# A change to a kernel

A Trainium2 kernel in raw Bass. Each change is traced through the code before it is run; then its result is given, and at the end why.

## The inputs

From the reference program:

~~~python
D_MODEL = 1024
BATCH = 1
SEQ = 512
DEPTH = 1
HEAD_DIM = 64
DIL_GROUPS = ((128, 1), (512, 4), (2048, 16))
DIL_HEADS_PER_GROUP = 4
N_DIL_HEADS = DIL_HEADS_PER_GROUP * len(DIL_GROUPS)
N_SB_HEADS = 8
DIL_WIDTH = N_DIL_HEADS * HEAD_DIM
DIL_OUT_WIDTH = DIL_HEADS_PER_GROUP * HEAD_DIM
SB_WIDTH = N_SB_HEADS * HEAD_DIM
D_FF = 4 * D_MODEL
BLOCK = 128
RMS_EPS = 1e-6
NEG_INF = -1e30
IN_COLS = 3 * DIL_WIDTH + 3 * SB_WIDTH + 2 * D_MODEL
SPLITS = (DIL_WIDTH, 2 * DIL_WIDTH, 3 * DIL_WIDTH,
          3 * DIL_WIDTH + SB_WIDTH, 3 * DIL_WIDTH + 2 * SB_WIDTH, 3 * DIL_WIDTH + 3 * SB_WIDTH,
          3 * DIL_WIDTH + 3 * SB_WIDTH + D_MODEL)
CHUNK = 64
N_META = 16
EPS = 1e-6
POOL_WIDTH = 512
POOL_GROUPS = 4
POOL_GROUP_DIM = POOL_WIDTH // POOL_GROUPS
POOL_WINDOWS = (2, 4, 8, 16)
GLA_HEADS = 4
GLA_DK = 64
GLA_DV = 128
GLA_KEY = GLA_HEADS * GLA_DK
GLA_VAL = GLA_HEADS * GLA_DV
GLA_GATE_RANK = 16
GLA_TAU = 16.0
D_FF_2 = 4 * D_MODEL
def setup_inputs(seed=0):
    out = dict(first_inputs(seed))
    for name, value in second_inputs(seed + 1).items():
        if name != "x":
            out[name + "_2"] = value
    return out
def setup_inputs(seed=0):
    import zlib
    import numpy as np
    out = dict(_drawn_inputs(seed))
    spreads = {}
    factors = {'norm_mix_g': 4.122,
     'b_gate': 8.0,
     'b_gate_2': 3.797,
     'gla_norm_2': 4.107,
     'norm_mlp_g': 4.287}
    for name, (base, spread) in spreads.items():
        noise = np.random.default_rng([zlib.crc32(name.encode()), seed]).standard_normal(out[name].shape)
        drawn = base * np.exp(spread * noise) if base else spread * noise
        out[name] = __import__('jax').numpy.asarray(drawn.astype(out[name].dtype))
    for name, factor in factors.items():
        out[name] = (out[name] * factor).astype(out[name].dtype)
    return out
~~~

## The kernel

This version passes the check below. Parts that the changes do not touch are left out, as marked.

~~~python
from contextlib import ExitStack
import concourse.bass as bass
from concourse import mybir
F32 = mybir.dt.float32
F32R = mybir.dt.float32r
I32 = mybir.dt.int32
BF16 = mybir.dt.bfloat16
U32 = mybir.dt.uint32
ALU = mybir.AluOpType
ACT = mybir.ActivationFunctionType
AX_X = mybir.AxisListType.X
P = 128
DM = 1024
KT = DM // P
S1 = 512
# ... lines 16 to 21 left out
D_FF = 4 * DM
CHUNKS = D_FF // DM
NEG = -1.0e30
EPS = 1.0e-6
# ... lines 26 to 38 left out
T_QKV_A, T_GATE_A, T_QKV_B, T_GATE_B, T_UP_A, T_UP_B, T_OUT, T_MLP = 0, 18, 26, 38, 46, 54, 62, 70
T2 = T_MLP + 16 * CHUNKS
T2_K, T2_LR, T2_Q, T2_A, T2_V, T2_R, T2_PM, T2_GY = (
    T2, T2 + 2, T2 + 3, T2 + 5, T2 + 9, T2 + 13, T2 + 17, T2 + 18)
T2_GB = T2_GY + 16
# ... lines 44 to 49 left out
N2_POOL, N2_PM, N2_O, N2_M, N2_FFN = N2_MIX + 8, N2_MIX + 12, N2_MIX + 16, N2_MIX + 20, N2_MIX + 28
N2_HID = N2_FFN + 8
def staged(n):
    return n + 1 - sum(KT for n0 in (N_MIX, N_MLP, N2_MIX, N2_FFN) if n0 < n)
def make_loads():
    loads, t = [], 0
    def add(name, at, kt, slabs):
# ... lines 57 to 59 left out
    def wide(name, base, tiles, kt=KT):
        n = 2 * KT // kt
        for i in range(0, tiles, n):
            add(name, base + i * P, kt, n)
# ... lines 64 to 66 left out
    wide("w_in", 3 * DIL_W + 3 * SB_W + DM, 8)
# ... lines 68 to 72 left out
    for c in range(CHUNKS):
        wide("mlp_in", c * DM, 8)
        for i in range(4):
            add("mlp_out", (c, i), KT, 2)
    assert t == T2
    wide("w_in_2", 768, 2)
    add("w_in_2", 2048, KT, 1)
# ... lines 80 to 83 left out
    add("pool_mix", 0, 4, 1)
    for i in range(0, 8, 2):
        add("w_in_2", 2064 + i * P, KT, 2)
        add("pool_out", i * P, 4, 2)
    wide("w_in_2", 2064 + DM, 8)
    wide("gla_out", 0, 8, 4)
    wide("w_out_2", 0, 8)
    assert t == T2_MLP
    second_mlp = len(loads)
    for c in range(CHUNKS):
        wide("mlp_in_2", c * DM, 8)
        for i in range(4):
            add("mlp_out_2", (c, i), KT, 2)
    return loads, first_mlp, second_mlp
def make_between():
    between = {t: [] for t in range(T2, T2_MLP)}
    between[T2_LR + 1] += [("gate_up",)]
# ... lines 101 to 107 stand in the diff
        if y < units:
            between[t] += [("unit_d", y)]
        if 0 <= y - 1 < units:
            between[t] += [("unit_qk", y - 1)]
        if 0 <= y - 2 < units:
            between[t] += [("unit_mm", y - 2)]
        t += 1
        if t == T2_PM:
            t += 1
    assert t <= T2_GY + 8
    between[T2_GY + 7] += [("kv", 0)]
    between[T2_GY + 8] += [("kv", 1)]
    for j in range(2):
        t = T2_GY + 11 + 4 * j
        between[t] += [("o_mm", j)]
        between[t + 1] += [("o_sq", j)]
        between[t + 2] += [("o_scale", j)]
        between[t + 3] += [("o_norm", 2 * j)]
        between[t + 5] += [("o_norm", 2 * j + 1)]
    return between
def build(nc, d):
    loads, first_mlp, second_mlp = make_loads()
    between = make_between()
# ... lines 131 to 134 left out
    def weight_view(name, at, kt, cols):
        if name == "pool_mix":
            return d["w_pool_mix_2"][0].rearrange("g c e -> c g e")
        if name in ("mlp_out", "mlp_out_2"):
            c, i = at
            w = d["w_mlp_out" if name == "mlp_out" else "w_ff2_2"][0]
            return w[c * DM:(c + 1) * DM, i * 256:(i + 1) * 256].rearrange("(k p) n -> p k n", p=P)
# ... lines 142 to 146 left out
    with ctx:
# ... lines 148 to 154 left out
        raw = sb("raw", [P, 2, 2 * DM])
        wh, wl = sb("wh", [P, 2, DM], F32R), sb("wl", [P, 2, DM], F32R)
        F = sb("F", [P, 2, S2])
        SQ = sb("SQ", [P, 2, META + S2])
        SS, RS = sb("SS", [P, S2]), sb("RS", [P, S2])
        ident, ones = sb("ident", [P, P]), sb("ones", [P, P])
# ... lines 161 to 163 left out
        stat = sb("stat", [P, 5, 16])
# ... lines 165 to 168 left out
        arena = sb("arena", [P, AR])
        ps = ctx.enter_context(nc.psum_tensor("ps", [P, 8, 512], F32))
        def region(at, *shape):
            n = 1
            for s in shape:
                n *= s
            assert at + n <= AR, (at, shape)
            v = arena[:, at:at + n]
            if len(shape) == 2:
                v = v.rearrange("p (a b) -> p a b", a=shape[0])
            return v
# ... lines 180 to 183 left out
        Vna = region(7936, 4, 768)
        Lg = [region(11008, 2, 512), region(12032, 2, 512)]
        PT = region(13568, 2, 512)
        onat = [region(14848, 256), region(19200, 256)]
        vt = region(13568, 2, 512)
        GA = region(15104, 8, 512)
        qb, kb = region(1792, 4, 512), region(3840, 4, 512)
        Vnb = region(5888, 4, 512)
        GB = region(7936, 8, 512)
        Cs = [region(12032, 1024), region(13056, 1024)]
# ... lines 194 to 200 stand in the diff
        DI4 = arena[:, 11264:11392].bitcast(I32)
        DM4 = arena[:, 11392:11520].bitcast(I32)
        PEN, PEN2 = region(11520, 256), region(11776, 256)
        E1, E4 = region(12032, 128), region(12160, 128)
        k2, q2 = region(0, 2, PADL), region(1152, 2, S1)
        bS = region(2176, 2, PADL)
        la = region(3328, 2, PADL)
        Kn = region(3328, 2, CH * 8)
        GB2 = region(0, 8, S1)
        Ed = region(4480, 2, S1)
# ... lines 211 to 215 left out
        Qs = region(11136, 2, S1)
        sr = region(12160, 4, S1)
        apad = region(12160, 2, S2)
        G2 = region(14208, 2, S1)
        reset = region(14208, PADL)
        UU = region(15232, 2, S2)
        E2 = lr = region(16288, S2)
        v2 = region(16816, 4, PADL)
        ma = region(15232, 8, S1)
        SQ2, SS2 = region(8576, 2, S1), region(9600, S2)
# ... lines 226 to 232 stand in the diff
        Y_BANKS = (1, 3, 4, 5)
# ... lines 234 to 239 stand in the diff
        w_first, xt_copied_act = sem("w_first"), sem("xt_copied_act")
        x_summed, x_diag = sem("x_summed"), sem("x_diag")
        hi_ready, lo_ready = sem("hi_ready"), sem("lo_ready")
        slab_done, evac_done = sem("slab_done"), sem("evac_done")
        f_ready, hi_split, act_ready = sem("f_ready"), sem("hi_split"), sem("act_ready")
        sq_ready, ss_done = sem("sq_ready"), sem("ss_done")
        stat_done, ms_ready, sqrt_ready, rstd_ready = (
            sem("stat_done"), sem("ms_ready"), sem("sqrt_ready"), sem("rstd_ready"))
        consts_ready, pool_step = sem("consts_ready"), sem("pool_step")
        di_ready, dist_step = sem("di_ready"), sem("dist_step")
# ... lines 250 to 252 left out
        xt_psum, xt_copied, meta_psum, meta_copied = (
            sem("xt_psum"), sem("xt_copied"), sem("meta_psum"), sem("meta_copied"))
# ... lines 255 to 295 left out
        def pool_bank(g):
            slot = 2 * ((T2_PM + 1) % 2)
# ... lines 298 to 346 left out
        def _(sp):
            def load_x(i):
                at = slice(i * 256, (i + 1) * 256)
                sp.dma_start(xnat[:, :, at], d["x"][0].rearrange("(a p) d -> p a d", p=P)[:, :, at])\
# ... lines 351 to 369 left out
            def mlp_loads(which, w1, w2):
                t0, _, p0 = MLPS[which]
                with sp.Fori(0, CHUNKS - 1) as c:
                    for i in range(8):
                        sp.wait_ge(lo_ready, t0 + 16 * c + 2 * i - 2)
                        if i < 4:
                            src = w1[:, bass.ds(c * DM + i * 256, 256)]
                        else:
                            src = w2[bass.ds(c * DM, DM), (i - 4) * 256:(i - 3) * 256]
# ... lines 379 to 408 left out
        def _(pool):
# ... lines 410 to 415 left out
            after(pool.memset(ident[:, :], 0.0))
            pool.memset(ones[:, :], 1.0).then_inc(consts_ready, 1)
            pool.affine_select(out=ident[:, :], in_=ident[:, :], compare_op=ALU.not_equal, fill=1.0, base=0,
# ... lines 419 to 426 left out
            pool.tensor_copy(identb[:, :], ident[:, :]).then_inc(futureb_ready, 1)
# ... lines 428 to 430 left out
            def add_squares(norm, kind):
                w = width(kind)
                pool.wait_ge(stat_done, norm)
                for m in range(KT - 1):
                    f = 8 * (norm - 1) + m
                    pool.wait_ge(sq_ready, f + 1)
                    if m == 0:
                        pool.tensor_copy(SS[:, 0:w], SQ[:, f % 2, 0:w]).then_inc(ss_done, 1)
                    else:
                        pool.wait_ge(ss_done, f)
                        pool.tensor_tensor(SS[:, 0:w], SS[:, 0:w], SQ[:, f % 2, 0:w], ALU.add).then_inc(ss_done, 1)
# ... lines 442 to 465 left out
            after(pool.tensor_tensor(msq[:, 0:4, :], msq[:, 0:4, :], msq[:, 4:8, :], ALU.add))
            after(pool.tensor_tensor(msq[:, 0:2, :], msq[:, 0:2, :], msq[:, 2:4, :], ALU.add))
            pool.tensor_tensor(SS2[:, 0:META], msq[:, 0, :], msq[:, 1, :], ALU.add).then_inc(meta_sum, 1)
            pool.wait_ge(stat_done, 2)
            for m in range(KT - 1):
                f = 8 + m
                pool.wait_ge(sq_ready, f + 1)
                if m == 0:
                    pool.tensor_copy(SS[:, 0:S1], SQ[:, f % 2, 0:S1]).then_inc(ss_done, 1)
                else:
                    pool.wait_ge(ss_done, f)
                    pool.tensor_tensor(SS[:, 0:S1], SS[:, 0:S1], SQ[:, f % 2, 0:S1], ALU.add).then_inc(ss_done, 1)
# ... lines 478 to 480 left out
                else:
                    pool.wait_ge(ss2_done, m)
                    pool.tensor_tensor(SS2[:, META:S2], SS2[:, META:S2], SQ2[:, m % 2, :], ALU.add)\
                        .then_inc(ss2_done, 1)
            done = 0
            for g in range(4):
                pool.wait_ge(evac_done, T2_A + g + 1)
                if g >= 1:
                    pool.wait_ge(f_ready, staged(N2_POOL + g - 1))
# ... lines 490 to 492 left out
                for k in range(g + 1):
# ... lines 494 to 496 left out
                    pool.tensor_tensor(nxt[:, lo:], cur[:, lo:], cur[:, lo - s:S2 - s], ALU.add)\
# ... lines 498 to 504 left out
        def _(act):
            def convert(t):
                if t >= T_END:
                    return
                p, half, kt, n = slab[t]
                if t == 0:
                    act.wait_ge(w_first, 16)
                elif half == 0 or t == 1:
                    act.wait_ge(w_landed[p % 2], 16 * (p // 2 + 1))
                if t >= 2:
                    act.wait_ge(slab_done, t - 1)
                if t == T2_LR:
                    act.activation(lr_slab(0), raw_slab(t)[:, :, 0:16], ACT.Copy).then_inc(hi_ready, 1)
                else:
                    act.activation(w_slab(wh, t % 2, kt), raw_slab(t), ACT.Copy).then_inc(hi_ready, 1)
            def split(n, dst, src):
                act.wait_ge(f_ready, staged(n))
# ... lines 522 to 537 left out
            def stats(norm):
                act.wait_ge(ms_ready, norm + 1)
                act.activation(RS[:, 0:S1], RS[:, 0:S1], ACT.Sqrt).then_inc(sqrt_ready, 1)
            def gate(t, g, col=None):
                act.wait_ge(evac_done, t + 1)
                act.activation(g, g, ACT.Tanh, bias=halfb[:, col:col + 1] if col is not None else 0.0,
                               scale=0.5).then_inc(gate_done, 1)
            def mlp_chunk(which, c, last):
                t0, n0, p0 = MLPS[which]
                w = width(which)
                for j in range(16):
                    t = t0 + j
                    def weights():
                        if last and j >= 14:
                            convert(t + 16 * c + 2)
# ... lines 553 to 561 left out
                    if j < 8:
                        act.wait_ge(f_ready, staged(n0) + 8 * c + j)
                        act.activation(HIDDEN[which][0][:, j, 0:w], F[:, (n0 + j) % 2, 0:w], ACT.Copy)\
                           .then_inc(hi_split, 1)
                    elif last:
                        m = j - 8
                        act.wait_ge(evac_done, t + 16 * c + 1)
# ... lines 569 to 595 left out
            act.preload_act_table(ACT.Sqrt)
            act.wait_ge(gain_ready, 1)
            def x_copy(m):
                act.wait_ge(xt_psum, m + 1)
                act.activation(X[:, m, META:S2], ps[:, X_BANKS[m % 5], :], ACT.Copy).then_inc(xt_copied_act, 1)
            def x_hi(m):
                if m in X_ON_ACT:
                    act.wait_ge(xt_copied_act, X_ON_ACT.index(m) + 1)
                else:
                    act.wait_ge(xt_copied, X_ON_DVE.index(m) + 1)
                act.activation(Ah[:, m, 0:S1], X[:, m, META:S2], ACT.Copy,
                               scale=vecT[:, G_MIX + m:G_MIX + m + 1]).then_inc(hi_split, 1)
            x_copy(1)
            x_hi(0)
            convert(0)
            x_hi(1)
            x_hi(2)
            x_copy(3)
            x_hi(3)
            convert(1)
            x_hi(4)
            x_copy(5)
# ... lines 618 to 631 stand in the diff
                   .then_inc(vnat_copied, 1)
            for t in range(T_QKV_A + 3, T_GATE_A):
                convert(t + 1)
                if t == T_QKV_A + 9:
                    act.wait_ge(vec_ready, 1)
                    act.activation(halfb[:, :], vecT[:, B_GATE:B_GATE + 16], ACT.Copy, scale=0.5)\
                       .then_inc(halfb_ready, 1)
                if t >= T_QKV_A + 14:
                    v_copy(t - 14, Vna[:, :, (t - 14) * P:(t - 13) * P])
            v_copy(4, Vna[:, :, 4 * P:5 * P])
            convert(T_GATE_A + 1)
            v_copy(5, Vna[:, :, 5 * P:6 * P])
            act.wait_ge(halfb_ready, 1)
            def dil_exp(u):
# ... lines 646 to 648 left out
                for b in range(2):
                    x = 2 * u + b
                    act.activation(Lg[u % 2][:, b, 0:ncol], Lg[u % 2][:, b, 0:ncol], ACT.Exp,
                                   bias=stat[:, 1, x:x + 1], scale=0.125,
                                   accum_out=stat[:, 2, x:x + 1]).then_inc(probs_ready, 1)
# ... lines 654 to 662 left out
            for u in range(DIL_STEPS):
                if u >= 1:
                    convert(T_GATE_A + u + 1)
# ... lines 666 to 673 left out
            for t in range(T_GATE_A + DIL_STEPS, T_GATE_B):
                convert(t + 1)
# ... lines 676 to 701 left out
            for i in range(SB_STEPS):
                if i % 2 == 0 and i < 16:
                    convert(T_GATE_B + i // 2 + 1)
                elif i >= 16:
                    convert(T_UP_A + i - 16 + 1)
# ... lines 707 to 714 left out
            for t in range(T_UP_A + SB_STEPS - 16, T_UP_B + 1):
                convert(t + 1)
            for m in range(KT):
                convert(T_UP_B + m + 2)
                split(N_MERGE + m, Ah[:, m, 0:S1], F[:, (N_MERGE + m) % 2, 0:S1])
            act.preload_act_table(ACT.Sqrt)
            for m in range(KT):
                if m >= 1:
                    convert(T_OUT + m + 1)
                feed(1, N_MLP + m, m, G_MLP, ONE, Bh, lambda: act.wait_ge(evac_done, T_OUT + m + 1))
            convert(T_MLP + 1)
            stats(1)
# ... lines 727 to 743 left out
            def job(what):
# ... lines 745 to 747 left out
                elif kind == "v_rows":
# ... lines 749 to 777 left out
                elif kind == "o_sq":
# ... lines 779 to 782 left out
                    for x in range(8):
                        hh, r, i = x // 4, x // 2 % 2, x % 2
                        act.activation(osq[:, x, :], ps[:, 4 + 2 * hh + r, i * P:(i + 1) * P], ACT.Square,
                                       accum_out=stat[:, 0, 8 * j + x:8 * j + x + 1]).then_inc(o_sq, 1)
                elif kind == "o_scale":
                    j = what[1]
                    act.wait_ge(o_ms, j + 1)
                    r = stat[:, 1, 8 * j:8 * j + 8]
                    act.activation(r, r, ACT.Sqrt).then_inc(o_sqrt, 1)
# ... lines 792 to 799 left out
            def evac(t):
                if t == T2_PM:
                    for g in range(4):
                        n = N2_PM + g
                        split(n, Ah[:, 4 + g, 0:S1], F[:, n % 2, 0:S1])
                elif T2_R <= t < T2_PM:
                    i = t - T2_R
                    act.wait_ge(evac_done, t + 1)
# ... lines 808 to 810 left out
                elif T2_GY <= t < T2_GB and (t - T2_GY) % 4 < 2:
                    gate(t, G2[:, (t - T2_GY) % 2, :])
# ... lines 813 to 819 left out
            for t in range(T2, T2_OUT):
                if t > T2:
                    convert(t + 1)
                if t == T2:
                    act.wait_ge(ms_ready, 3)
                    act.activation(RS[:, :], RS[:, :], ACT.Sqrt).then_inc(sqrt_ready, 1)
                    act.activation(RS1, RS1, ACT.Sqrt).then_inc(sqrt1_ready, 1)
                if t > T2:
                    evac(t - 1)
                for what in between[t]:
                    job(what)
            evac(T2_OUT - 1)
            for m in range(KT):
                convert(T2_OUT + m + 1)
                feed(3, N2_FFN + m, m, G_FFN2, REAL, Ah, lambda: act.wait_ge(evac_done, T2_OUT + m + 1))
            convert(T2_MLP + 1)
            stats(3)
            mlp(REAL)
            act.wait_ge(ms_ready, 5)
            act.activation(r_tok, r_tok, ACT.Sqrt).then_inc(sqrt_ready, 1)
            act.wait_ge(rstd_ready, 5)
# ... lines 841 to 845 left out
        def _(dve):
            def convert(t):
                if t >= T_END:
                    return
                kt = slab[t][2]
                dve.wait_ge(hi_ready, t + 1)
                if t == T2_LR:
                    dve.tensor_tensor(lr_slab(16), raw_slab(t)[:, :, 0:16], lr_slab(0), ALU.subtract)\
                       .then_inc(lo_ready, 1)
                else:
                    dve.tensor_tensor(w_slab(wl, t % 2, kt), raw_slab(t), w_slab(wh, t % 2, kt), ALU.subtract)\
                       .then_inc(lo_ready, 1)
# ... lines 858 to 860 left out
            def add_square(norm, m, kind):
# ... lines 862 to 865 left out
                dve.tensor_tensor(SS[:, 0:w], SS[:, 0:w], SQ[:, f % 2, 0:w], ALU.add).then_inc(ss_done, 1)
# ... lines 867 to 874 left out
            def stats(norm):
                dve.wait_ge(stat_done, norm + 1)
                dve.tensor_scalar(RS[:, 0:S1], ps[:, 7, :], 1.0 / DM, EPS, ALU.mult, ALU.add).then_inc(ms_ready, 1)
                dve.wait_ge(sqrt_ready, norm + 1)
                dve.reciprocal(RS[:, 0:S1], RS[:, 0:S1]).then_inc(rstd_ready, 1)
                dve.wait_ge(rstd_ready, norm + 1)
            def scaled(t, dst, kind, rows=P):
                scale = RS[0:rows, META:S2] if kind == REAL else RS[0:rows, 0:width(kind)]
                dve.wait_ge(slab_done, t + 1)
                dve.tensor_tensor(tokens(dst, kind), dense_psum(t, kind)[0:rows], tokens(scale, kind), ALU.mult)\
                   .then_inc(evac_done, 1)
            def gated(t, no, g, dst, kind):
                dve.wait_ge(slab_done, t + 1)
                dve.wait_ge(gate_done, no + 1)
                dve.scalar_tensor_tensor(out=dst, in0=g, scalar=1.0, in1=dense_psum(t, kind),
                                         op0=ALU.add, op1=ALU.mult).then_inc(evac_done, 1)
            def add_half(t, m, kind):
                dve.wait_ge(slab_done, t + 1)
                x = X[:, m, META:S2]
                dve.scalar_tensor_tensor(out=x, in0=dense_psum(t, kind), scalar=0.5, in1=x,
                                         op0=ALU.mult, op1=ALU.add).then_inc(evac_done, 1)
            def add_residual(t, ps_t, m, kind):
                dve.wait_ge(slab_done, t + 1)
                dve.tensor_tensor(X[:, m, META:S2], X[:, m, META:S2], dense_psum(ps_t, kind), ALU.add)\
                   .then_inc(evac_done, 1)
            def mlp_chunk(which, c, last):
                t0, n0, p0 = MLPS[which]
                w = width(which)
                for j in range(16):
                    t = t0 + j
                    def weights():
                        if last and j >= 14:
                            convert(t + 16 * c + 2)
# ... lines 908 to 913 left out
                    if j < 8:
                        f = F[:, (n0 + j) % 2, 0:w]
                        dve.wait_ge(slab_done, t + 16 * c + 1)
                        dve.tensor_tensor(f, dense_psum(t, which), RS[:, 0:w], ALU.mult).then_inc(evac_done, 1)
                        dve.wait_ge(evac_done, t + 16 * c + 1)
                        dve.scalar_tensor_tensor(out=f, in0=f, scalar=0.0, in1=f, op0=ALU.max, op1=ALU.mult)\
                           .then_inc(f_ready, 1)
# ... lines 921 to 923 left out
                    else:
                        add_residual(t + 16 * c, t, j - 8, which)
                        if last:
# ... lines 927 to 929 left out
                            if which == ONE:
                                if m == KT - 1:
# ... lines 932 to 934 left out
                                    dve.tensor_tensor(SS2[:, META:S2], SS2[:, META:S2], SQ2[:, m % 2, :], ALU.add)\
# ... lines 936 to 950 left out
            def vectors_and_distances():
# ... lines 952 to 955 left out
                dve.scalar_tensor_tensor(out=PEN, in0=DI0, scalar=-1.0, in1=PEN, op0=ALU.mult, op1=ALU.add)\
                   .then_inc(dist_step, 1)
                dve.wait_ge(dist_step, 3)
                dve.tensor_tensor(D0, PEN, PEN2, ALU.add).then_inc(bias_ready, 1)
# ... lines 960 to 963 left out
                dve.scalar_tensor_tensor(out=E1, in0=DI4, scalar=-4.0, in1=E1, op0=ALU.mult, op1=ALU.add)\
                   .then_inc(dist_step, 1)
                dve.wait_ge(dist_step, 7)
                dve.tensor_tensor(E4, E4, E1, ALU.add).then_inc(dist_step, 1)
# ... lines 968 to 981 left out
            def x_copy(m):
                dve.wait_ge(xt_psum, m + 1)
                dve.tensor_copy(X[:, m, META:S2], ps[:, X_BANKS[m % 5], :]).then_inc(xt_copied, 1)
# ... lines 985 to 988 left out
            convert(0)
            x_copy(2)
            x_lo(1)
            x_lo(2)
            x_lo(3)
            convert(1)
            x_copy(4)
            x_lo(4)
            x_copy(6)
            x_lo(5)
# ... lines 999 to 1007 stand in the diff
                    dve.wait_ge(vtrans_done, i - 13)
                dst = qa[:, i, :] if i < 6 else ka[:, i - 6, :] if i < 12 else vt[:, i % 2, :]
                if i < 6:
                    return by_block(dst), src.rearrange("p (n r c) -> p n r c", n=4, c=4)
                if i in (6, 7, 12, 13):
                    return dst, src
                return by_class(dst), src.rearrange("p (i c) -> p i c", c=4)
            for t in (0, 1):
# ... lines 1016 to 1023 stand in the diff
                dve.wait_ge(slab_done, t)
                dst, src = qkv_a(t - 1, dense_psum(t - 1, ONE))
# ... lines 1026 to 1031 stand in the diff
                n, jp, nb, w, c1 = dil_unit(u)
                lg, ncol = Lg[u % 2], c1 + 2 * w
                dve.wait_ge(scores_done, u + 1)
                if u >= 2:
                    dve.wait_ge(pt_psum, u - 1)
                for b in range(2):
                    dve.scalar_tensor_tensor(out=lg[:, b, 0:c1], in0=D0[:, 256 - c1:256],
                                             scalar=8.0 * SLOPES[2 * jp + b], in1=ps[:, 2 + b, 0:c1],
                                             op0=ALU.mult, op1=ALU.add).then_inc(logits_done, 1)
                dve.tensor_tensor(lg[:, :, c1:ncol].rearrange("p b (g x) -> p b g x", g=2),
                                  ps[:, 2:4, c1:ncol].rearrange("p b (g x) -> p b g x", g=2),
                                  D12[:, 2 * jp:2 * jp + 2, :, P - w:P], ALU.add).then_inc(logits_done, 1)
                dve.wait_ge(logits_done, 3 * u + 3)
                two = slice(2 * u, 2 * u + 2)
                dve.tensor_reduce(stat[:, 0, two], lg[:, :, 0:ncol], AX_X, ALU.max).then_inc(max_done, 1)
                dve.wait_ge(max_done, u + 1)
                dve.tensor_scalar(stat[:, 1, two], stat[:, 0, two], -0.125, None, ALU.mult).then_inc(negmax_ready, 1)
            def dil_norm(u):
# ... lines 1050 to 1052 left out
                dve.reciprocal(stat[:, 3, two], stat[:, 2, two]).then_inc(rden_done, 1)
# ... lines 1054 to 1058 left out
                dve.tensor_tensor(onat[k % 2][:, cols].rearrange("p (b x) -> p b x", b=2),
                                  ps[:, 7, cols].rearrange("p (b x) -> p b x", b=2),
                                  stat[:, 3, two].unsqueeze(2).to_broadcast([P, 2, DH]), ALU.mult).then_inc(o_norm, 1)
# ... lines 1062 to 1073 left out
            for u in range(DIL_STEPS):
# ... lines 1075 to 1082 left out
                convert(T_GATE_A + u + 1)
                if u >= 5 and u % 2 == 1:
                    oa_lo((u - 5) // 2)
            for t in range(T_GATE_A + DIL_STEPS, T_GATE_B + 1):
                qkv_b(t - 1)
                if t < T_GATE_B:
                    convert(t + 1)
# ... lines 1090 to 1108 left out
            for i in range(SB_STEPS):
# ... lines 1110 to 1113 left out
                if i >= 16:
                    convert(T_UP_A + i - 16 + 1)
                elif i % 2 == 0:
                    convert(T_GATE_B + i // 2 + 1)
# ... lines 1118 to 1121 left out
            for m in range(SB_STEPS - 17, KT):
                merge_a(m)
                convert(T_UP_A + m + 2)
            for m in range(KT):
# ... lines 1126 to 1131 left out
                dve.wait_ge(evac_done, t + 1)
                dve.tensor_tensor(f, f, GA[:, m, :], ALU.add).then_inc(f_ready, 1)
                convert(t + 2)
# ... lines 1135 to 1137 left out
            for m in range(KT):
                if m >= 1:
                    convert(T_OUT + m + 1)
                add_half(T_OUT + m, m, ONE)
                feed(1, N_MLP + m, m, G_MLP, ONE, Bh, Bl)
            convert(T_MLP + 1)
            stats(1)
            mlp(ONE)
            def first_stats():
                dve.wait_ge(stat_done, 3)
                dve.tensor_scalar(RS1, ps[:, 7, :], 1.0 / DM, EPS, ALU.mult, ALU.add).then_inc(ms1_step, 1)
                dve.wait_ge(ms1_step, 1)
                dve.tensor_scalar(RS[:, META:S2], RS1, EPS, None, ALU.mult).then_inc(ms1_step, 1)
                dve.wait_ge(ms1_step, 2)
                dve.scalar_tensor_tensor(out=RS[:, META:S2], in0=ps[:, 6, :], scalar=1.0 / DM, in1=RS[:, META:S2],
                                         op0=ALU.mult, op1=ALU.add)
                dve.tensor_scalar(RS[:, 0:META], ps[:, 5, 0:META], 1.0 / DM, EPS, ALU.mult, ALU.add)\
                   .then_inc(ms_ready, 1)
                dve.wait_ge(sqrt_ready, 3)
                dve.reciprocal(RS[:, :], RS[:, :]).then_inc(rstd_ready, 1)
                dve.wait_ge(rstd_ready, 3)
            def residual(m):
                if m == 0:
                    dve.wait_ge(sqrt1_ready, 1)
                    dve.reciprocal(RS1, RS1).then_inc(ms1_step, 1)
                    dve.wait_ge(ms1_step, 3)
                x = X[:, m, META:S2]
                dve.scalar_tensor_tensor(out=x, in0=x, scalar=vecT[:, G_FIN + m:G_FIN + m + 1], in1=RS1,
                                         op0=ALU.mult, op1=ALU.mult).then_inc(x_normed, 1)
            def mixed_lo(g):
                n = N2_PM + g
                split(n, Al[:, 4 + g, 0:S1], F[:, n % 2, 0:S1], Ah[:, 4 + g, 0:S1])
            def silu(i):
                dve.wait_ge(silu_tanh, i + 1)
                dve.scalar_tensor_tensor(out=sr[:, i, :], in0=G2[:, i % 2, :], scalar=1.0, in1=sr[:, i, :],
                                         op0=ALU.add, op1=ALU.mult).then_inc(silu_done, 1)
            def evac(t):
                if t < T2_LR:
                    scaled(t, k2[:, t - T2_K, PAD:PADL], ALL)
                elif t == T2_LR:
                    scaled(t, lr[0:32, :], ALL, 32)
                elif t < T2_A:
                    dve.wait_ge(slab_done, t + 1)
                    dve.scalar_tensor_tensor(out=q2[:, t - T2_Q, :], in0=dense_psum(t, REAL), scalar=0.125,
                                             in1=RS[:, META:S2], op0=ALU.mult, op1=ALU.mult).then_inc(evac_done, 1)
                elif t < T2_V:
                    scaled(t, apad[:, (t - T2_A) % 2, :], ALL)
                elif t < T2_R:
                    scaled(t, v2[:, t - T2_V, PAD:PADL], ALL)
# ... lines 1187 to 1194 stand in the diff
                        n = N2_PM + g
# ... lines 1196 to 1205 stand in the diff
                    i = t - T2_GY
                    if i == 0:
                        dve.wait_ge(silu_done, 4)
                    if i % 4 < 2:
                        scaled(t, G2[:, i % 2, :], REAL)
                    else:
                        m = i // 4 * 2 + i % 2
                        if m == 0:
                            dve.wait_ge(vr_psum, 5)
                        gated(t, 16 + m, G2[:, i % 2, :], ma[:, m, :], REAL)
                elif t < T2_GO:
                    scaled(t, GB2[:, t - T2_GB, :], REAL)
                elif t < T2_OUT:
# ... lines 1219 to 1222 left out
                    dve.wait_ge(evac_done, t + 1)
                    if m >= 2:
                        dve.wait_ge(act_ready, n - 1)
                    dve.tensor_tensor(f, ma[:, m, :], g, ALU.add).then_inc(f_ready, 1)
            def job(what):
                kind = what[0]
                if kind == "gate_up":
                    for j in range(2):
                        dve.wait_ge(gu_psum, j + 1)
                        dve.tensor_scalar(tokens(UU[:, j, :], 2), ps[:, 4 + 2 * j:6 + 2 * j, 0:HALF2],
                                          vecT[:, B_GATE2 + j:B_GATE2 + j + 1], None, ALU.add).then_inc(u_ready, 1)
                elif kind == "decay":
                    for j in range(2):
# ... lines 1236 to 1239 left out
                        dve.tensor_tensor_scan(bS[:, j, :], reset, la[:, j, :], 0.0, ALU.mult, ALU.add)\
# ... lines 1241 to 1252 left out
                elif kind == "unit_qk":
                    y = what[1]
                    l, j = y // 2, y % 2
                    if l == U_DIAG // 2:
                        dve.sem_inc(qk_ready, 1)
# ... lines 1258 to 1288 left out
                elif kind == "kv":
# ... lines 1290 to 1294 left out
                    for c in range(8):
# ... lines 1296 to 1299 left out
                        else:
                            ins = dve.scalar_tensor_tensor(out=dst, in0=st[:, j, (c - 1) * P:c * P],
                                                           scalar=ebe[:, j, c:c + 1], in1=kv,
                                                           op0=ALU.mult, op1=ALU.add)
                        ins.then_inc(st_done, 1)
                        dve.wait_ge(st_done, 8 * j + c + 1)
                elif kind == "o_scale":
                    j = what[1]
                    r = stat[:, 1, 8 * j:8 * j + 8]
                    dve.wait_ge(o_sq, 8 * j + 8)
                    dve.tensor_scalar(r, stat[:, 0, 8 * j:8 * j + 8], 4.0 / P, 4.0 * EPS, ALU.mult, ALU.add)\
                       .then_inc(o_ms, 1)
                    dve.wait_ge(o_sqrt, j + 1)
                    dve.reciprocal(r, r).then_inc(o_rstd, 1)
# ... lines 1314 to 1321 left out
                elif kind == "o_norm":
# ... lines 1323 to 1333 left out
                    ins.then_inc(f_ready, 1)
                    split(n, Al[:, h, 0:S1], f, Ah[:, h, 0:S1])
                elif kind == "pool_split":
# ... lines 1337 to 1341 left out
                    dve.scalar_tensor_tensor(out=f, in0=wsum[:, g % 2, META:S2], scalar=1.0 / w,
                                             in1=apad[:, g % 2, META:], op0=ALU.mult, op1=ALU.subtract)\
                       .then_inc(f_ready, 1)
                    split(n, Al[:, g, 0:S1], f, Ah[:, g, 0:S1])
            def merged_lo(m):
                n = N2_M + m
                split(n, Bl[:, m, 0:S1], F[:, n % 2, 0:S1], Bh[:, m, 0:S1])
            dve.wait_ge(zeros2_ready, 1)
            for t in range(T2, T2_OUT + 1):
                if t == T2 + 1:
                    first_stats()
                if t > T2:
                    evac(t - 1)
# ... lines 1355 to 1365 stand in the diff
                if t < T2_OUT:
                    for what in between[t]:
                        job(what)
            for m in range(KT):
                if m >= 1:
                    convert(T2_OUT + m + 1)
                add_half(T2_OUT + m, m, REAL)
                feed(3, N2_FFN + m, m, G_FFN2, REAL, Ah, Al)
            convert(T2_MLP + 1)
            stats(3)
            mlp(REAL)
            dve.wait_ge(stat_done, 5)
            dve.tensor_scalar(r_tok, ps[:, 7, 0:4], 1.0 / DM, EPS, ALU.mult, ALU.add).then_inc(ms_ready, 1)
            dve.wait_ge(sqrt_ready, 5)
            dve.reciprocal(r_tok, r_tok).then_inc(rstd_ready, 1)
            dve.wait_ge(rstd_ready, 5)
# ... lines 1382 to 1386 left out
        def _(pe):
# ... lines 1388 to 1404 left out
            def slab_start(t):
                pe.wait_ge(lo_ready, t + 1)
                if t >= 2:
                    pe.wait_ge(evac_done, t - 1)
# ... lines 1409 to 1414 left out
            def stats(norm):
                if norm == 0:
                    pe.wait_ge(x_diag, 4)
                else:
                    pe.wait_ge(ss_done, 8 * norm)
                pe.matmul(ps[:, 7, :], ones[:, :], SS[:, 0:S1], start=True, stop=True).then_inc(stat_done, 1)
# ... lines 1421 to 1425 left out
            def mlp_chunk(which, c, last):
                t0, n0, _ = MLPS[which]
                for j in range(1, 16 if last else 17):
                    t = t0 + j
                    pe.wait_ge(lo_ready, t + 16 * c + 1)
                    pe.wait_ge(evac_done, t + 16 * c - 1)
# ... lines 1432 to 1439 left out
            def turn_y(m):
# ... lines 1441 to 1443 left out
                for a in range(4):
                    mm = pe.transpose(ps[:, Y_BANKS[a], (m % 4) * P:(m % 4 + 1) * P], Y[:, m, a * P:(a + 1) * P],
                                      ident[:, :])
                mm.then_inc(y_psum, 1)
            def mlp(which):
                norm, feed_n = (1, N_MLP) if which == ONE else (3, N2_FFN)
                slab_with_stats(MLPS[which][0], NORMED[which], which, split_ready(feed_n),
                                lambda: stats(norm))
# ... lines 1452 to 1454 left out
            def turn_x(m):
                pe.wait_ge(x_in[m // 2], 16)
                if m >= 5:
                    if m - 5 in X_ON_ACT:
                        pe.wait_ge(xt_copied_act, X_ON_ACT.index(m - 5) + 1)
                    else:
                        pe.wait_ge(xt_copied, X_ON_DVE.index(m - 5) + 1)
                for a in range(4):
                    mm = pe.transpose(ps[:, X_BANKS[m % 5], a * P:(a + 1) * P],
                                      xnat[:, a, m * P:(m + 1) * P], ident[:, :])
                mm.then_inc(xt_psum, 1)
            def turn_vectors():
                pe.wait_ge(params_in, 16 * 12)
                pe.wait_ge(gain_ready, 1)
                pe.transpose(ps[:, 5, 0:G_MIX], vrow[0:G_MIX, :], ident[0:G_MIX, 0:G_MIX]).then_inc(vec_psum, 1)
                for m in range(KT):
                    mm = pe.transpose(ps[:, 4, m * META:(m + 1) * META], mnat[0:META, m * P:(m + 1) * P],
                                      ident[0:META, 0:META])
# ... lines 1473 to 1475 left out
            pe.transpose(ps[:, 5, 0:KT], grow[0:KT, :], ident[0:KT, 0:KT]).then_inc(gain_psum, 1)
            def first_slabs(t, k):
                if k == 0:
                    slab_start(t)
                mm = products(t, t, KT, Ah, Al, 0, ONE, k, k + 1, split_ready(N_MIX))
                if k == KT - 1:
                    mm.then_inc(slab_done, 1)
            for m in range(4):
                turn_x(m)
            first_slabs(0, 0)
            first_slabs(0, 1)
            turn_x(4)
            first_slabs(0, 2)
            turn_x(5)
            first_slabs(0, 3)
            first_slabs(1, 0)
            first_slabs(1, 1)
            turn_x(6)
            first_slabs(1, 2)
            turn_x(7)
# ... lines 1496 to 1519 stand in the diff
                if u >= 1:
                    pe.wait_ge(logits_done, 3 * u)
                for b in range(2):
                    rows = slice(DH * b, DH * b + DH)
                    pe.matmul(ps[:, 2 + b, 0:c1], qa[rows, jp, n * P:(n + 1) * P],
                              ka[rows, jp, (n + 1 - nb) * P:(n + 1) * P], start=True, stop=True)
                for g in (1, 2):
                    i, col = 2 * g + jp, c1 + (g - 1) * w
                    for c in range(4):
                        for b in range(2):
# ... lines 1530 to 1534 left out
            def dil_turn(u):
# ... lines 1536 to 1540 left out
                for b in range(2):
                    for i in range(nb):
                        pe.transpose(ps[:, 4 + b, i * P:(i + 1) * P], lg[:, b, i * P:(i + 1) * P], ident[:, :])
                for b in range(2):
                    for g in range(2):
                        mm = pe.transpose(ps[0:w, 4 + b, c1 + g * P:c1 + (g + 1) * P],
                                          lg[:, b, c1 + g * w:c1 + (g + 1) * w], ident[:, :])
# ... lines 1548 to 1569 left out
            def oa_turn(k):
# ... lines 1571 to 1573 left out
                for i in range(2):
                    mm = pe.transpose(ps[:, 6, i * P:(i + 1) * P], onat[k % 2][:, i * P:(i + 1) * P], ident[:, :])
                mm.then_inc(oT_psum, 1)
            pe.wait_ge(late_scaled, 2)
            for u in range(DIL_STEPS):
                full_slab(T_GATE_A + u, Ah, Al, 0, ONE)
                if u == 0:
                    pe.wait_ge(evac_done, T_GATE_A)
# ... lines 1582 to 1590 left out
            for t in range(T_GATE_A + DIL_STEPS, T_GATE_B):
                full_slab(t, Ah, Al, 0, ONE)
                i = t - T_QKV_B - 9
                if i >= 0:
                    pe.wait_ge(evac_done, t)
# ... lines 1596 to 1611 left out
            def sb_turn(w):
# ... lines 1613 to 1616 left out
                for b in range(2):
                    for i in range(n + 1):
                        mm = pe.transpose(ps[:, 4 + b, i * P:(i + 1) * P], pair(Sg[w % 2], nk)[:, b, i * P:(i + 1) * P],
                                          ident[:, :])
# ... lines 1621 to 1635 left out
            for i in range(SB_STEPS):
                if i < 16:
# ... lines 1638 to 1643 left out
                    if i == 0:
                        pe.wait_ge(evac_done, T_GATE_B)
# ... lines 1646 to 1664 left out
            def first_stats():
                pe.wait_ge(ss_done, 16)
                pe.matmul(ps[:, 7, :], ones[:, :], SS[:, 0:S1], start=True, stop=True)
                pe.wait_ge(ss2_done, 8)
                pe.matmul(ps[:, 6, :], ones[:, :], SS2[:, META:S2], start=True, stop=True)
                pe.matmul(ps[:, 5, 0:META], ones[:, :], SS2[:, 0:META], start=True, stop=True).then_inc(stat_done, 1)
            pe.wait_ge(meta_split, 1)
            slab_with_stats(T2, (Bh, Bl), ALL, split_ready(N2_MIX), first_stats)
            def job(what):
                kind = what[0]
                if kind == "gate_up":
                    pe.wait_ge(evac_done, T2_LR + 1)
                    pe.wait_ge(ms_ready, 3)
# ... lines 1678 to 1682 left out
                elif kind == "v_rows":
                    h = what[1]
                    pe.wait_ge(evac_done, T2_V + h + 1)
# ... lines 1686 to 1689 left out
                    for m in range(4):
                        mm = pe.transpose(ps[:, 6 + h % 2, m * P:(m + 1) * P], v2[:, h, m * P:(m + 1) * P], ident[:, :])
                    mm.then_inc(vr_psum, 1)
                    if h == 3:
                        pe.wait_ge(vr_copied, 3)
                        for g in range(4):
                            mm = pe.transpose(ps[0:CH, 6, g * P:(g + 1) * P], v2[:, g, 4 * P:PADL], ident[:, :])
                        mm.then_inc(vr_psum, 1)
                elif kind == "unit_mm":
# ... lines 1699 to 1716 left out
                    else:
                        for m in range(4):
                            mm = pe.transpose(ps[:, 6 + j, m * P:(m + 1) * P], Kp[:, j, m * P:(m + 1) * P], ident[:, :])
# ... lines 1720 to 1761 left out
                elif kind == "o_scale":
                    j = what[1]
                    if j == 1:
                        pe.wait_ge(f_ready, staged(N2_O + 1))
                    for hh in range(2):
                        pe.wait_ge(o_copied, 2 * j + hh + 1)
                        for r in range(2):
                            for i in range(2):
                                e = 2 * i + r
                                mm = pe.transpose(ps[:, 1 + 2 * hh, e * P:(e + 1) * P],
                                                  On[:, hh, (2 * r + i) * P:(2 * r + i + 1) * P], ident[:, :])
                        mm.then_inc(o_turned, 1)
            for t in range(T2, T2_OUT):
                if t == T2_PM:
# ... lines 1776 to 1783 left out
                elif T2_GY <= t < T2_GB and (t - T2_GY) % 4 >= 2:
                    full_slab(t, Ah, Al, 4, REAL, split_ready(N2_PM))
# ... lines 1786 to 1796 left out
                elif t < T2_Q or T2_A <= t < T2_R:
                    if t > T2:
# ... lines 1799 to 1801 left out
                for what in between[t]:
# ... lines 1803 to 1807 left out
            for a in range(4):
                mm = pe.matmul(ps[:, 7, a:a + 1], SS[:, a * P:(a + 1) * P], ones[:, 0:1], start=True, stop=True)
            mm.then_inc(stat_done, 1)
# ... lines 1811 to 1815 left out
def kernel(**inputs):
# ... lines 1817 to 1825 left out
    aps["out"] = nc.dram_tensor("out_0", (1, S1, DM), F32, kind="ExternalOutput").ap()
# ... lines 1827 to 1829 left out
~~~

## The check

Each version is built for the chip and then run in the instruction-level simulator with its race detector on. The run must end, and the outputs must be finite and agree with the reference within bounds. A version can fail by a data race, a semaphore race, a deadlock, NaN or inf, wrong values, a read of memory that it has not written, or a refusal by the build. The simulator fills memory that was never written with NaN and refuses most reads of bytes that still belong to an earlier tile.

## Change 1, to the kernel above

~~~diff
--- before.py
+++ after.py
@@ -101,7 +101,7 @@
     between[T2_LR + 2] += [("decay",)]
     for g in range(4):
         between[T2_A + g + 2] += [("pool_split", g)]
-        between[T2_V + g + 1] += [("v_rows", g)]
+        between[T2_V + g + 2] += [("v_rows", g)]
     units = 2 * (len(LEVELS) + 3)
     t = T2_A
     for y in range(units + 2):
@@ -194,7 +194,7 @@
         Sg = [F[:, :, :].rearrange("p a b -> p (a b)"), SQ[:, :, :].rearrange("p a b -> p (a b)")]
         PTb = region(14080, 2, 512)
         vtb = region(14080, 2, 512)
-        xnat = region(1792, 4, 1024)
+        xnat = region(15104, 4, 1024)
         mnat = region(5888, 1024)
         vrow, grow = region(6912, 128), region(7040, 128)
         DI0 = arena[:, 11008:11264].bitcast(I32)
@@ -226,7 +226,7 @@
         gain2 = region(10128, KT)
         meta2 = region(10136, KT, META)
         msq = region(10264, KT, META)
-        RS1 = region(4480, S1)
+        RS1 = region(7552, S1)
         wsum = SQ
         Y = region(0, 8, S1)
         ON = region(4096, 4, DM)
@@ -234,6 +234,7 @@
         X_BANKS = (2, 3, 4, 6, 7)
         X_ON_ACT, X_ON_DVE = (1, 3, 5), (0, 2, 4, 6, 7)
         r_tok = stat[:, 4, 0:4]
+        r_x = stat[:, 4, 8:12]
         params_in, gain_in = sem("params_in"), sem("gain_in")
         x_in = [sem(f"x_in{i}") for i in range(4)]
         w_landed = [sem("w_landed0"), sem("w_landed1")]
@@ -618,14 +619,15 @@
             x_hi(5)
             x_hi(6)
             x_hi(7)
+            convert(2)
             for a in range(4):
                 if a >= 1:
                     act.wait_ge(x_summed, a)
                 act.activation(SQ[:, :, :].rearrange("p a b -> p (a b)")[:, 0:DM], xnat[:, a, :], ACT.Square,
                                accum_out=stat[:, 4, 4 + a:5 + a]).then_inc(x_summed, 1)
-            convert(2)
             convert(3)
-            stats(0)
+            act.wait_ge(ms_ready, 1)
+            act.activation(r_x, r_x, ACT.Sqrt).then_inc(sqrt_ready, 1)
             def v_copy(i, dst):
                 act.wait_ge(vtrans_done, i + 1)
                 act.activation(dst, ps[:, 6 + i % 2, :].rearrange("p (a b) -> p a b", a=4), ACT.Copy)\
@@ -999,9 +1001,6 @@
             x_copy(7)
             x_lo(6)
             x_lo(7)
-            for a in range(4):
-                dve.wait_ge(x_summed, a + 1)
-                dve.tensor_scalar(SS[:, a * P:(a + 1) * P], ident[:, :], stat[:, 4, 4 + a:5 + a], None, ALU.mult)                   .then_inc(x_diag, 1)
             def qkv_a(t, src):
                 i = t - T_QKV_A
                 if i >= 14:
@@ -1016,8 +1015,18 @@
                 dve.wait_ge(slab_done, t + 1)
                 dve.tensor_copy(*qkv_a(t, dense_psum(t, ONE))).then_inc(evac_done, 1)
                 convert(t + 2)
-            stats(0)
-            for t in (0, 1):
+            dve.wait_ge(x_summed, 4)
+            dve.tensor_scalar(r_x, stat[:, 4, 4:8], 1.0 / DM, EPS, ALU.mult, ALU.add).then_inc(ms_ready, 1)
+            dve.wait_ge(sqrt_ready, 1)
+            dve.reciprocal(r_x, r_x).then_inc(rstd_ready, 1)
+            dve.wait_ge(rstd_ready, 1)
+            for a in range(4):
+                dve.tensor_scalar(SS[:, a * P:(a + 1) * P], ident[:, :], stat[:, 4, 8 + a:9 + a], None, ALU.mult)\
+                   .then_inc(x_diag, 1)
+            dve.wait_ge(stat_done, 1)
+            dve.tensor_copy(RS[:, 0:S1], ps[:, 7, :]).then_inc(x_diag, 1)
+            dve.wait_ge(x_diag, 5)
+            def late_scale(t):
                 q, r = qkv_a(t, RS[:, 0:S1])
                 dve.tensor_tensor(q, q, r, ALU.mult).then_inc(late_scaled, 1)
             for t in range(T_QKV_A + 3, T_GATE_A + 1):
@@ -1026,6 +1035,8 @@
                 dve.tensor_tensor(dst, src, qkv_a(t - 1, RS[:, 0:S1])[1], ALU.mult).then_inc(evac_done, 1)
                 if t < T_GATE_A:
                     convert(t + 1)
+                if t in (T_QKV_A + 4, T_QKV_A + 5):
+                    late_scale(t - T_QKV_A - 4)
                 if t == T_QKV_A + 7:
                     vectors_and_distances()
             def dil_softmax(u):
@@ -1187,8 +1198,6 @@
                 elif t < T2_PM:
                     i = t - T2_R
                     scaled(t, sr[:, i, :], REAL)
-                    if i >= 1:
-                        silu(i - 1)
                 elif t == T2_PM:
                     dve.wait_ge(slab_done, t + 1)
                     for g in range(4):
@@ -1196,10 +1205,13 @@
                         dve.wait_ge(act_ready, n - 1)
                         dve.tensor_scalar(F[:, n % 2, 0:S1], pool_bank(g), vecT[:, POOL_SC + g:POOL_SC + g + 1], None,
                                           ALU.mult).then_inc(f_ready, 1)
-                        if g >= 1:
+                        if g == 0:
+                            dve.wait_ge(f_ready, staged(N2_PM))
+                            dve.sem_inc(evac_done, 1)
+                        else:
                             mixed_lo(g - 1)
-                    dve.wait_ge(f_ready, staged(N2_PM + 3))
-                    dve.sem_inc(evac_done, 1)
+                        if g == 1:
+                            convert(T2_GY + 1)
                     mixed_lo(3)
                     silu(3)
                 elif t < T2_GB:
@@ -1355,11 +1367,13 @@
                     if t == T2_OUT:
                         merged_lo(6)
                         merged_lo(7)
-                    convert(t + 1)
-                if T2 < t < T2_A:
-                    residual(2 * (t - T2 - 1))
-                    residual(2 * (t - T2 - 1) + 1)
-                if t == T2_A:
+                    if t != T2_GY:
+                        convert(t + 1)
+                    if T2_R + 2 <= t <= T2_PM:
+                        silu(t - T2_R - 2)
+                for m in {T2_Q: (0,), T2_Q + 1: (1, 2), T2_A: (3, 4), T2_A + 1: (5, 6, 7)}.get(t, ()):
+                    residual(m)
+                if t == T2_A + 2:
                     dve.wait_ge(x_normed, KT)
                 if T2_GO + 2 <= t < T2_OUT:
                     merged_lo(t - T2_GO - 2)
@@ -1496,24 +1510,27 @@
             first_slabs(1, 3)
             for k in range(4, KT):
                 first_slabs(0, k)
-                first_slabs(1, k)
+                if k >= 5:
+                    first_slabs(1, k - 1)
+            first_slabs(1, KT - 1)
             def v_turn(i, src):
                 if i >= 2:
                     pe.wait_ge(vnat_copied, i - 1)
                 for a in range(4):
                     mm = pe.transpose(ps[:, 6 + i % 2, a * P:(a + 1) * P], src[:, a * P:(a + 1) * P], ident[:, :])
                 mm.then_inc(vtrans_done, 1)
-            pe.wait_ge(xt_copied, len(X_ON_DVE))
-            pe.wait_ge(xt_copied_act, len(X_ON_ACT))
-            stats(0)
             for t in range(2, T_GATE_A):
                 full_slab(t, Ah, Al, 0, ONE)
+                if t == 2:
+                    pe.wait_ge(xt_copied, len(X_ON_DVE))
+                    pe.wait_ge(xt_copied_act, len(X_ON_ACT))
+                    stats(0)
                 if t == 3:
                     turn_vectors()
                 if t >= 13:
                     pe.wait_ge(evac_done, t)
                     if t == 13:
-                        pe.wait_ge(ms_ready, 1)
+                        pe.wait_ge(x_diag, 5)
                     v_turn(t - 13, vt[:, (t - 1) % 2, :])
             def dil_scores(u):
                 n, jp, nb, w, c1 = dil_unit(u)
~~~

### Trace

1. The hunks in order:
   - `between`: `v_rows` moves one slab later (PE banks 6 and 7, `vr_psum`).
   - `xnat` moves from 1792 to 15104 in the arena.
   - `RS1` moves from 4480 to 7552.
   - `r_x` is new: `stat[:, 4, 8:12]`.
   - ACT: `convert(2)` precedes the squares, and the square root acts on `r_x` instead of `RS`.
   - DVE: the diagonals in `SS` are built later and hold rstd. `RS` is copied from bank 7, `x_diag` reaches 5, and `late_scale` runs at t=4 and 5.
   - DVE, second layer: `silu` follows `convert`. In the `T2_PM` evacuation `evac_done` rises after g=0 and `convert(T2_GY+1)` comes after g=1. The residuals move later.
   - PE: slab 1 runs one k behind slab 0, `stats(0)` follows slab 2, and bank 7 is guarded by `x_diag` 5.

2. `xnat` now covers 15104..19200, exactly `GA`. Its neighbours are `onat[0]` at 14848..15104 and `onat[1]` from 19200, so it only touches them, and `onat[1]` already requires AR ≥ 19456. Does a `GA` write meet a late `xnat` read? The readers are `turn_x` and the ACT squares. DVE executes `wait_ge(x_summed, 4)` during the first slabs, long before the T_GATE_A slabs, and the `xt_psum` waits of the copies cover the transposes. The move also suits the new order: slabs 0 and 1 are evacuated into `qa` before `x_summed` is awaited. The exact place of `qa` is left out.

3. First slabs on PE. The earlier lines give slab 0 k=0..3 and slab 1 k=0..3. The loop gives:
   - k=4: slab 0 k=4.
   - k=5: slab 0 k=5, slab 1 k=4.
   - k=6: slab 0 k=6, slab 1 k=5.
   - k=7: slab 0 k=7, slab 1 k=6.
   - Afterwards: slab 1 k=7.

   Each k occurs once per slab, and `slab_done` reaches 1, then 2. ACT `convert(2)` waits for `slab_done` 1 and overwrites only slot 0 of `wh`, which slab 0 has finished with. `convert(3)` waits for 2.

4. Is there a cycle through the new statistics?
   - DVE waits `slab_done` 1, evacuates slab 0 and runs `convert(2)`, which needs `hi_ready` 3. ACT issues that before the squares.
   - PE slab 2 needs `lo_ready` 3 and `evac_done` 1; both come.
   - DVE evacuates slab 1, and `convert(3)` needs `hi_ready` 4, after the squares and `slab_done` 2.
   - DVE then waits `x_summed` 4 and raises `ms_ready` to 1. ACT takes the square root and raises `sqrt_ready` to 1. DVE takes the reciprocal and waits `rstd_ready` 1.
   - Four diagonals take `x_diag` to 4. PE, after slab 2, passes `x_diag` 4 and raises `stat_done` to 1. DVE copies bank 7 into `RS`, `x_diag` reaches 5, and DVE waits for it.

   No cycle. The totals of `ms_ready`, `sqrt_ready` and `rstd_ready` each still gain one, so `stats(1)` finds its 2.

5. Values: `ones.T @ SS`, with diagonal blocks holding rstd, puts in column a*128+k the rstd of token a*128+k on every partition. The sum times 1.0/DM plus EPS, then sqrt and reciprocal, is the same formula as before, taken per token first. The `r_x` operands are [128, 4] fp32 in SBUF, each scalar is [P, 1], and the copy has one PSUM input with an SBUF output. All are legal.

6. The Trainium skill (VectorE: DVE Perf Modes) says that the DRAIN does not make a same-engine read after write safe. The diagonals read `r_x` behind `wait_ge(rstd_ready, 1)`, and the users of `RS` stand behind `wait_ge(x_diag, 5)`. The in-place `late_scale` on `qa[:, 0]` and `qa[:, 1]` follows waits on increments that DVE issued after those writes. Both calls precede `T_GATE_A`, and PE waits `late_scaled` 2.

7. Bank 7: before `stats(0)` PE has both X copy waits. The next printed use is `v_turn` with i=1 at t=14, after PE waits `x_diag` 5 at t=13, which follows the DVE read. `turn_vectors` uses banks 4 and 5 at t=3, after the copy waits at t=2. `SS` is next overwritten by pool behind `stat_done` 1.

8. Residuals: T2+3 has m=0; T2+4 has 1 and 2; T2+5 has 3 and 4; T2+6 has 5, 6 and 7. That is eight in all, and `x_normed` 8 is awaited at T2+7. `RS1` had to leave 4480 because `Ed` starts there and `unit_d` begins at T2_A. From `bS` at 2176 and `la` at 3328, PADL is 576. At 7552..8064 `RS1` clears `Ed` (ends 5504) and `SQ2` (starts 8576). Could a unit buffer own 7552? The names between are left out. The wait at T2_A+2 precedes the DVE jobs of the first `unit_mm`, and `unit_qk` 0 at T2_A+1 is issued after the last residual. This fits a buffer first filled by `unit_mm`, but the printed lines cannot prove it.

9. `silu`: i=0, 1, 2 run at loop steps T2_R+2, +3 and +4, the same steps as before but after `convert`. Does that convert wait for ACT while ACT waits for `silu`? ACT converts at the top of each step, before `evac`. At T2_R+3 its `hi_ready` comes before the tanh for i=2 that could need `silu_done`. No cycle. `silu(3)` still follows, and i=0 of GY waits `silu_done` 4.

10. `T2_PM` evacuation, run by hand. T2 is 134 and T2_PM is 151.
    - g=0: F is written, DVE waits for it, and `evac_done` reaches 152.
    - g=1: the scaling, `mixed_lo(0)`, then `convert(153)`.
    - g=2 and g=3: scaling with `mixed_lo(1)` and `mixed_lo(2)`, then `mixed_lo(3)`.

    F slot 0 or 1 is reused at g+2 after its low split. `convert(153)` needs ACT's `convert(153)`, which ACT runs at T2_GY before its splits, so no hang. It happens once, since the loop skips t == T2_GY.

11. May PE overwrite a pool bank too early? Slab 153 needs `lo_ready` 154, which now follows the reads for g=0 and g=1, and `evac_done` 152. If groups 0 and 1 hold the dense banks of slabs 152 and 153, and groups 2 and 3 the spare ones, everything is ordered. The return line of `pool_bank` and the PE branch for T2_GY are left out. `slot = 2 * ((T2_PM + 1) % 2)` is slab 153's pair under the parity rule.

12. `v_rows`: the jobs fall at T2_V+2..T2_V+5, the last being T2_R+1. They wait `evac_done` T2_V+h+1, already nearer to being met. `ma`, which covers `v2`, is first written at T2_GY+2 behind `vr_psum` 5. PE, ACT and DVE share the table, so their job order stays equal. The unit transposes' guards on banks 6 and 7 are left out.

13. No fault follows from the printed lines. The riskiest access is slab 153's write against the pool reads, closed by `if g == 1: convert(T2_GY + 1)` if the banks map as step 11 sets out. Next is `RS1` at 7552, ordered by the `unit_qk` increments after the residuals. A race at one of these two places is the main remaining danger; the forecast is a pass.

Verdict before the run: it passes the check (chance of passing: 80 in 100).

### Result

The version passed the check.

## Why change 1 passed

A near version failed with a data race:

~~~text
RaceCondition: Single-core race (core 0)
READ(arena) without proper synchronization with prior op WRITE(arena) which is DVE instruction #17, but this READ is only synchronized with DVE instructions through #16.
Prior Instruction I-1979 : DVE TensorCopy wait:S[slab_done]>=1 out=[dt.float32@arena_set+1792:[[19456, 128], [128, 4], [1, 32], [32, 4]]] in=[dt.float32@ps_set:[[4096, 128], [1, 512]]]  update:S[evac_done]++1
Current Instruction I-642 : ACT Activation out=[dt.float32@SQ_set:[[1088, 128], [1, 1024]], dt.float32@stat_set+68:[[80, 128], [1, 1]]] in=[dt.float32@arena_set+1792:[[19456, 128], [1, 1024]], 0, 1, 0] func=ActivationFunctionType.Square  update:S[x_summed]++1
~~~

From that version to this one:

~~~diff
--- before.py
+++ after.py
@@ -195,5 +195,5 @@
         PTb = region(14080, 2, 512)
         vtb = region(14080, 2, 512)
-        xnat = region(1792, 4, 1024)
+        xnat = region(15104, 4, 1024)
         mnat = region(5888, 1024)
         vrow, grow = region(6912, 128), region(7040, 128)
~~~

The easiest place to break is the raw `x` held in `xnat`. This change moves DVE's diagonals, and with them the waits on `x_summed`, from before the evacuations of slabs 0 and 1 to after them. In the kernel before the change, `dve.wait_ge(x_summed, a + 1)` for all four `a` held those evacuations back until ACT's squares were done.

In the new order DVE waits only for `slab_done` 1 before it writes slab 0 into `qa`. The near version's message places that write at arena offset 1792, and `xnat` also began there. Nothing orders the write with ACT's first `Square`, which reads 1024 floats from 1792. The message names this pair: the TensorCopy waiting `slab_done`>=1 and the Activation updating `x_summed`.

`xnat = region(15104, 4, 1024)` removes the overlap. It covers 15104..19200, exactly the space of `GA`, between `onat[0]` and `onat[1]`. DVE passes `dve.wait_ge(x_summed, 4)` in the first layer's QKV phase, and the gate slabs that fill `GA` come later. The transposes' reads precede the X copies through `xt_psum`. The rule comes from the message: a write and a read of the same bytes on two engines need an ordering between them.

On a chip. No chip run of this version is shown, and a pass in the simulator leaves that open.

The trace in hindsight. The forecast was right. Step 2 decided it: it saw that slabs 0 and 1 now reach `qa` before `x_summed` is awaited and that `xnat` lies clear of them. It left the place of `qa` open; the near message gives 1792. Step 13 did not rank this access as the riskiest.

Step 11 is false in "everything is ordered" for its supposed mapping. By the printed `slab_start`, slab 152 needs only `lo_ready` 153 and `evac_done` 151, both met before the group 0 read, so by those waits group 0 in slab 152's dense bank would be unordered. The real banks and the PE branch that issues slab 152 are left out.

The simulator pass covers the doubts on `RS1` at 7552, the pool banks and the guards of `v_rows`. Steps 8, 11, 12 and 13 leaned on left-out lines there.

To carry over. When a change moves a semaphore wait later on an engine, list the writes that now run ahead of it and check whether any lands on the buffer whose readers that wait covered, here `qa` on the old `xnat`.
